# A change to a kernel

A Trainium2 kernel in raw Bass. Each change is traced through the code before it is run; then its result is given, and at the end why.

## The inputs

From the reference program:

~~~python
D_MODEL = 1024
BATCH = 1
SEQ = 128
DEPTH = 1
DEC_BATCH = 1
DEC_SEQ = 1024
PAST_LEN = 128
GRID_W = 64
H_A = 8
N_A = 64
D_A = H_A * N_A
H_B = 8
N_B = 64
D_B = H_B * N_B
LORA_W = 64
LORA_A = 64
LORA_G = 128
D_A_COLS = 3 * D_A + LORA_W + LORA_A + LORA_G
D_IN = D_A_COLS + 3 * D_B
WIN_R = 8
WIN_C = 16
N_EXPERTS = 16
EC_FACTOR = 2
D_EXPERT = 2816
RMS_EPS = 1e-6
GN_EPS = 64e-5
ATTN_SCALE = N_B ** -0.5
NEG_INF = -1e30
kernel_name = 'hybrid_rwkv7_natten_ec_diffusion_step'
_drawn_inputs = setup_inputs
def setup_inputs(seed: int = 0) -> dict:
    key = jax.random.key(seed)
    ks = jax.random.split(key, 40)
    nrm = lambda i, shape, s: jax.random.normal(ks[i], shape, jnp.float32) * s
    return {
        'x_prompt': nrm(0, (BATCH, SEQ, D_MODEL), 1.0),
        'x_sample': nrm(1, (DEC_BATCH, DEC_SEQ, D_MODEL), 1.0),
        'cache_na_k': nrm(2, (DEC_BATCH, DEPTH, PAST_LEN, H_B, N_B), 1.0),
        'cache_na_v': nrm(3, (DEC_BATCH, DEPTH, PAST_LEN, H_B, N_B), 1.0),
        'state_rwkv': nrm(4, (DEC_BATCH, DEPTH, 2, H_A, N_A, N_A), 0.5),
        'c': nrm(5, (DEC_BATCH, D_MODEL), 1.0),
        'c_ctx': nrm(6, (D_MODEL,), 1.0),
        'final_norm_g': 1.0 + nrm(7, (D_MODEL,), 0.05),
        'norm1_g': 1.0 + nrm(8, (DEPTH, D_MODEL), 0.05),
        'norm2_g': 1.0 + nrm(9, (DEPTH, D_MODEL), 0.05),
        'w_mod': nrm(10, (DEPTH, D_MODEL, 6 * D_MODEL), D_MODEL ** -0.5),
        'b_mod': nrm(11, (DEPTH, 6 * D_MODEL), 0.01),
        'w_in': nrm(12, (DEPTH, D_MODEL, D_IN), D_MODEL ** -0.5),
        'mu_prev': jax.random.uniform(ks[13], (DEPTH, D_A_COLS), jnp.float32, 0.0, 0.5),
        'mu_next': jax.random.uniform(ks[14], (DEPTH, D_A_COLS), jnp.float32, 0.0, 0.5),
        'w0': nrm(15, (DEPTH, 2, D_A), 0.5),
        'w_up': nrm(16, (DEPTH, 2, LORA_W, D_A), LORA_W ** -0.5),
        'a0': nrm(17, (DEPTH, 2, D_A), 0.5),
        'a_up': nrm(18, (DEPTH, 2, LORA_A, D_A), LORA_A ** -0.5),
        'g_up': nrm(19, (DEPTH, LORA_G, D_A), LORA_G ** -0.5),
        'k_k': 0.85 + nrm(20, (DEPTH, D_A), 0.05),
        'k_a': 1.0 + nrm(21, (DEPTH, D_A), 0.05),
        'r_k': nrm(22, (DEPTH, H_A, N_A), 0.1),
        'gn_g': 1.0 + nrm(23, (DEPTH, D_A), 0.05),
        'gn_b': nrm(24, (DEPTH, D_A), 0.01),
        'rpb': nrm(25, (DEPTH, H_B, 2 * WIN_R - 1, 2 * WIN_C - 1), 0.1),
        'w_out': nrm(26, (DEPTH, D_MODEL, D_MODEL), D_MODEL ** -0.5),
        'router': nrm(27, (DEPTH, D_MODEL, N_EXPERTS), D_MODEL ** -0.5),
        'e_gate': nrm(28, (DEPTH, N_EXPERTS, D_MODEL, D_EXPERT), D_MODEL ** -0.5),
        'e_up': nrm(29, (DEPTH, N_EXPERTS, D_MODEL, D_EXPERT), D_MODEL ** -0.5),
        'e_down': nrm(30, (DEPTH, N_EXPERTS, D_EXPERT, D_MODEL), D_EXPERT ** -0.5),
    }
def setup_inputs(seed=0):
    import zlib
    import numpy as np
    out = dict(_drawn_inputs(seed))
    spreads = {}
    factors = {'state_rwkv': 6.437, 'b_mod': 2.846, 'gn_g': 2.879, 'gn_b': 23.551, 'rpb': 3.77}
    for name, (base, spread) in spreads.items():
        noise = np.random.default_rng([zlib.crc32(name.encode()), seed]).standard_normal(out[name].shape)
        drawn = base * np.exp(spread * noise) if base else spread * noise
        out[name] = __import__('jax').numpy.asarray(drawn.astype(out[name].dtype))
    for name, factor in factors.items():
        out[name] = (out[name] * factor).astype(out[name].dtype)
    return out
~~~

## The kernel

This version passes the check below. Parts that the changes do not touch are left out, as marked.

~~~python
from contextlib import ExitStack
import concourse.bass as bass
from concourse import mybir
F32 = mybir.dt.float32
BF16 = mybir.dt.bfloat16
I32 = mybir.dt.int32
U32 = mybir.dt.uint32
ALU = mybir.AluOpType
ACT = mybir.ActivationFunctionType
AX = mybir.AxisListType
P = 128
D = 1024
KD = D // P
NS = 1024
NP = 128
NT = NS + NP
TILES = NT // P
CH = 64
CHUNKS = NT // CH
HEADS = 8
HN = 64
DA = HEADS * HN
PAIRS = HEADS // 2
# ... lines 24 to 38 left out
DECAY = 0.6065306597126334
# ... lines 40 to 42 left out
SH1, SC1, GT1, SH2, SC2, GT2 = range(6)
AHEAD = 4
RAW_WIDTH, SAMPLE, PROMPT = NT + 3, 1, NS + 2
# ... lines 46 to 51 left out
        self.bank = [ctx.enter_context(nc.psum_tensor(f"bank{i}", [P, 512], F32)) for i in range(8)]
    def sb(self, name, shape, dt=F32, ctx=None):
        return (ctx or self.ctx).enter_context(self.nc.sbuf_tensor(name, shape, dt))
    def sem(self, name):
        self.sems.append(self.nc.alloc_semaphore(name))
        return self.sems[-1]
# ... lines 58 to 66 left out
    def __init__(self, eng, sem, chip=None):
        self.eng, self.sem, self.base, self.count, self.chip = eng, sem, 0, 0, chip
# ... lines 69 to 82 left out
    return bass.AP(tensor=ap.tensor, offset=row * P, ap=[[P, n], [1, P]])
def head(K, A):
# ... lines 85 to 91 left out
    with ctx:
        def sb(name, shape, dt=F32):
            return K.sb("h_" + name, shape, dt, ctx=ctx)
        def sem(name):
            return K.sem("h_" + name)
# ... lines 97 to 107 left out
        xt = [sb(f"x{i}", [P, D]) for i in range(TILES)]
# ... lines 109 to 111 left out
        bank = K.bank
        rows_in, bias_in, bias_0 = sem("rows_in"), sem("bias_in"), sem("bias_zeroed")
        w_in = [sem(f"w_in{i}") for i in range(WB)]
        x_in = [sem(f"x_in{i}") for i in range(TILES)]
# ... lines 116 to 120 left out
        sq_ok, ms_ok, rt_ok, rc_ok, xn_ok = (sem(n) for n in ("sumsq", "meansq", "root", "recip", "xn_ok"))
# ... lines 122 to 127 left out
        with nc.Block() as block:
            @block.sync
            def _(sp):
# ... lines 131 to 137 left out
                for i in range(TILES):
                    src = A["x_sample"][0, i * P:(i + 1) * P, :] if i < 8 else A["x_prompt"][0, :, :]
                    sp.dma_start(xt[i][:, :], src).then_inc(x_in[i], 16)
# ... lines 141 to 147 left out
                for i in range(2):
                    c = (BLK + i) * P
                    sp.dma_start(K.wblk[i][:, :, :], w_in_v[:, :, c:c + P]).then_inc(wl_in[i], 16)
# ... lines 151 to 156 left out
                sp.dma_start(K.wblk[0][:, :, :], w_in_v[:, :, DA:DA + P]).then_inc(wk_in, 16)
                slabs(GROUPS * KD - 2, GROUPS * KD)
                for g in range(GROUPS):
                    sp.wait_ge(mod_ok, g + 1)
                    for j in range(CT):
                        part, k = 2 * g + j // 2, 4 * (j % 2)
# ... lines 163 to 196 left out
            def _(act):
                for name, row, n, src in (
# ... lines 199 to 203 left out
                    act.dma_start(vrows[row:row + n, :], rows_view(A[name], n, src)).then_inc(rows_in, 16)
                act.wait_ge(vec_ok, 1)
                nc.scalar.activation(sig[:, :], K.vecT[:, V_C:V_C + 16], ACT.Sigmoid).then_inc(sig_ok, 1)
                def squares(i):
                    act.wait_ge(x_in[i], 16)
                    nc.scalar.activation(junk[i % 2][:, :], xt[i][:, :], ACT.Square,
                                         accum_out=ss[:, 0, i:i + 1]).then_inc(sq_ok, 1)
# ... lines 211 to 221 left out
                act.wait_ge(a_ok, TILES)
                for k in range(4, 8):
                    for s, at, n in ((0, 0, NS), (1, NS, NP)):
                        last = nc.scalar.activation(K.hT[:, k, at:at + n], K.hT[:, k, at:at + n], ACT.Identity,
                                                    scale=K.s1[:, k, s:s + 1], bias=K.modT[:, SH1 * 8 + k, s:s + 1])
# ... lines 227 to 236 left out
            def _(dve):
# ... lines 238 to 246 left out
                def normalise(i):
                    dve.wait_ge(sq_ok, i + 1)
                    V.tensor_scalar(ss[:, 2, i:i + 1], ss[:, 0, i:i + 1], 1.0 / D, EPS, ALU.mult,
                                    ALU.add).then_inc(ms_ok, 1)
# ... lines 251 to 255 left out
                    V.tensor_scalar(xn[i % 2][:, :], xt[i][:, :], ss[:, 3, i:i + 1], None, ALU.mult).then_inc(xn_ok, 1)
                def biased(g):
                    dve.wait_ge(mm_ok, g + 1)
                    V.tensor_tensor(mod[:, g, :], bank[6 + g % 2][:, :], bias[:, g, :], ALU.add).then_inc(mod_ok, 1)
# ... lines 260 to 275 left out
                dve.wait_ge(d_ok, TILES)
# ... lines 277 to 314 left out
            def _(pe):
                pe.wait_ge(rows_in, 16 * 14)
# ... lines 317 to 360 left out
def rwkv(K, A):
# ... lines 362 to 369 left out
    with ctx:
        def sb(name, shape, dt=F32):
            return K.sb("r_" + name, shape, dt, ctx=ctx)
        HD, TABW = HEADS * (2 * WR - 1), P
        wblk = K.wblk
# ... lines 375 to 398 left out
        Z, U, S, SK, ST = (sb(n, [P, 2, HN]) for n in ("Z", "U", "S", "SK", "ST"))
        HS = [slice(h * HN, (h + 1) * HN) for h in range(2)]
        bank = K.bank
        def sem(name):
            return K.sem("r_" + name)
# ... lines 404 to 411 left out
        sq_ok, norm_ps, nroot_ok, nrs_ok = (sem(n) for n in ("ksq_ok", "norm_psum", "norm_root", "norm_recip"))
# ... lines 413 to 442 left out
        with nc.Block() as block:
            @block.sync
            def _(sp):
# ... lines 446 to 455 left out
                def receptance_weights(p):
                    sp.dma_start(wblk[1][:, :, :], w_in_v[:, :, p * P:(p + 1) * P]).then_inc(w_in[1], 16)
# ... lines 458 to 464 left out
                sp.dma_start(bass.AP(tensor=K.dram["spread"].tensor, offset=0,
                                     ap=[[TABW, HD], [HD * TABW, GRID], [1, TABW]]),
                             prow[:, :].unsqueeze(1).broadcast_to([HD, GRID, TABW])).then_inc(spread_ok, 16)
                for p in range(PAIRS):
# ... lines 469 to 472 left out
                    sp.dma_start(wblk[0][:, :, :], w_in_v[:, :, p * P + 2 * DA:p * P + 2 * DA + P]).then_inc(w_in[0], 16)
# ... lines 474 to 480 left out
                    else:
                        for i in range(2):
                            c = ACOLS + (2 - i) * DA
                            sp.dma_start(wblk[i][:, :, :], w_in_v[:, :, c:c + P]).then_inc(w_in[i], 16)
# ... lines 485 to 490 left out
                sp.wait_ge(w_in[0], 16 * (2 * PAIRS))
                sp.wait_ge(w_in[1], 16 * (PAIRS + 1))
            @block.tensor
            def _(pe):
# ... lines 495 to 545 left out
                for p in range(PAIRS):
# ... lines 547 to 568 left out
                    pe.wait_ge(sq_ok, p + 1)
# ... lines 570 to 777 left out
                pe.wait_ge(w_in[0], 16 * (2 * PAIRS))
# ... lines 779 to 785 left out
            def _(act):
                def copy_raw(first):
                    for c, (at, m) in enumerate(PIECES):
                        dst = at + SAMPLE if at < NS else PROMPT
# ... lines 790 to 802 left out
                def finish(p):
# ... lines 804 to 806 left out
                    nc.scalar.activation(rs[0:96, :], bank[0][0:96, 0:THIRD], ACT.Sqrt, bias=K.eps[0:96, 2:3],
                                         scale=1.0 / HN).then_inc(root_ok, 1)
                for p in range(PAIRS):
                    pv, pc = pv2[p % 2], pc2[p % 2]
                    def block_piece(i, c):
# ... lines 812 to 817 left out
                        dst = at + SAMPLE if at < NS else PROMPT
# ... lines 819 to 821 left out
                    def decays(d):
# ... lines 823 to 827 left out
                        nc.scalar.activation(e12[:, d, :], mid[:, d, 1, :], ACT.Exp,
                                             scale=-DECAY).then_inc(exps_ok, 1)
# ... lines 830 to 847 left out
                    nc.scalar.activation(kk[:, :], k[:, :], ACT.Square, scale=pv[:, 10:11]).then_inc(sq_ok, 1)
# ... lines 849 to 879 left out
                    def state_U(j):
                        act.wait_ge(ups, p * STEPS + j + 1)
                        nc.scalar.activation(U[:, :, :].rearrange("p d n -> p (d n)"), bank[6][:, P:2 * P], ACT.Copy,
                                             scale=-1.0).then_inc(u_ok, 1)
# ... lines 884 to 891 left out
                    def PV_KV(g):
# ... lines 893 to 895 left out
                        for d in range(2):
                            for i in range(2):
                                c, n = chunk_of(d, 2 * g + i), 2 * d + i
                                last = nc.scalar.activation(KV[g % 2][:, d, i, :],
                                                            bank[1][:, 256 + n * HN:256 + (n + 1) * HN], ACT.Copy,
                                                            scale=e12[:, d, c:c + 1])
# ... lines 902 to 921 left out
            def _(pool):
                pool.memset(prow[:, :], 0.0).then_inc(prow_ok, 1)
                for p in range(PAIRS):
# ... lines 925 to 931 left out
                    nc.gpsimd.tensor_tensor(kds[:, :], kds[:, :], aa[:, :], ALU.add).then_inc(kds_ok, 1)
            @block.vector
            def _(dve):
# ... lines 935 to 950 left out
                def constants(p):
# ... lines 952 to 956 left out
                    V.tensor_scalar(pc[:, 3:4], pv[:, 11:12], -1.0, 1.0, ALU.mult, ALU.add).then_inc(pv_ok, 1)
# ... lines 958 to 965 left out
                def finish(p):
# ... lines 967 to 970 left out
                    V.tensor_tensor(t0[:, :], t0[:, :], t1[:, :], ALU.add).then_inc(y_sum, 1)
# ... lines 972 to 997 left out
                    V.tensor_tensor(K.yA[:, p, :], kk[:, :], kds[:, :], ALU.add).then_inc(pair_ok, 1)
# ... lines 999 to 1003 left out
                def cumulated(p, d):
# ... lines 1005 to 1018 left out
                    if d:
                        V.tensor_tensor(t0[:, :], t1[:, :], sig[:, :], ALU.add).then_inc(exps_in, 1)
# ... lines 1021 to 1025 left out
                for p in range(PAIRS):
# ... lines 1027 to 1070 left out
                    def masked(g, d):
                        dve.wait_ge(mm, p * (2 * GR) + 2 * g + d + 1)
                        V.tensor_tensor(M[g % 3][:, d, :, :, :].rearrange("p i q t -> p (i q) t"),
                                        bank[d][:, :].rearrange("p (n t) -> p n t", t=P),
                                        K.causal[:, d, :, :].rearrange("p q t -> p (q t)").unsqueeze(1)
                                        .broadcast_to([P, 4, P]), ALU.mult).then_inc(m_ok, 1)
# ... lines 1077 to 1093 left out
                    def added(g, lev):
                        for d in range(2):
# ... lines 1096 to 1101 left out
                            V.tensor_tensor(TW[g % 2][:, d, a:2, :, :].rearrange("p a i t -> p (a i t)"),
                                            TW[g % 2][:, d, a:2, :, :].rearrange("p a i t -> p (a i t)"),
                                            bank[4 + d][:, a * P:2 * P], ALU.add).then_inc(tw_ok, 1)
                    def state_Z(j):
# ... lines 1106 to 1109 left out
                        V.tensor_tensor(Z[:, :, :], bank[6][:, 0:P].rearrange("p (d n) -> p d n", n=HN),
                                        PV[g % 2][:, :, i, :], ALU.add).then_inc(z_ok, 1)
                    def state_ahead(j):
# ... lines 1113 to 1116 left out
                        for d in range(2):
                            c = chunk_of(d, j)
                            last = V.scalar_tensor_tensor(SK[:, d, :], S[:, d, :], e12[:, d, c:c + 1],
                                                          KV[g % 2][:, d, i, :], ALU.mult, ALU.add)
                        last.then_inc(sk_ok, 1)
                    def state_S(j):
# ... lines 1123 to 1130 left out
                        for d in range(2):
                            c = chunk_of(d, j)
                            last = V.scalar_tensor_tensor(S[:, d, :], bank[6][:, 2 * P + d * HN:2 * P + (d + 1) * HN],
                                                          e12[:, d, c:c + 1], SK[:, d, :], ALU.mult, ALU.add)
                        last.then_inc(s_ok, 1)
                    eye = K.idc[:, :].unsqueeze(1).broadcast_to([P, 2, CH])
# ... lines 1137 to 1181 left out
def attention(K, A):
# ... lines 1183 to 1194 left out
    NU = len(units)
    ALL = PAIRS * NU
    TURNS = (0, 1, 2, 5)
    HS = [slice(h * HN, (h + 1) * HN) for h in range(2)]
    with ctx:
        def sb(name, shape, dt=F32):
            return K.sb("t_" + name, shape, dt, ctx=ctx)
        def sem(name):
            return K.sem("t_" + name)
        wblk = K.wblk + [sb("wq", [P, KD, P])]
        q, k = ([sb(f"{n}{i}", [P, NT]) for i in range(2)] for n in "qk")
        v = sb("v", [P, NT])
        vtok = [sb(f"vtok{i}", [P, TILES, P]) for i in range(2)]
# ... lines 1208 to 1216 left out
        st = sb("stats", [P, 3, 2 * NU])
        bank = K.bank
# ... lines 1219 to 1221 left out
        proj, t_ps, t_ok = sem("proj"), sem("tok_psum"), sem("tok_ok")
        q_ok, k_ok, v_ok = sem("q_ok"), sem("k_ok"), sem("v_ok")
        kv_st = sem("kv_stored")
        g_chain = sem("pool_chain")
        s_ps, s_ok, m_ok, e_ok = sem("score_psum"), sem("score_ok"), sem("max_ok"), sem("exp_ok")
# ... lines 1227 to 1232 stand in the diff
            return bank[(3, 4, 5, 0, 1, 2, 3, 4, 5)[n]] if p == 0 else bank[7]
        def turn_bank(p, u):
            return bank[6] if p == 0 and u in (1, 5) else bank[7]
        def count(p, per, i):
            return p * per + i
        with nc.Block() as block:
            @block.sync
            def _(sp):
                def weights(p, b):
                    c = ACOLS + (2, 1, 0)[b] * DA + p * P
                    sp.dma_start(wblk[b][:, :, :], w_in_v[:, :, c:c + P]).then_inc(w_in[b], 16)
# ... lines 1244 to 1249 left out
                def tables(p):
                    sv = bass.AP(tensor=K.dram["spread"].tensor, offset=GRID - 1,
# ... lines 1252 to 1257 left out
                def stores(p):
                    sp.wait_ge(t_ok, count(p, 4, 4))
                    sp.dma_start(A["new_v"].rearrange("a b t h n -> (a b t) (h n)")[:, p * P:(p + 1) * P],
                                 vtok[p % 2][:, TILES - 1, :]).then_inc(kv_st, 16)
# ... lines 1262 to 1267 left out
                for p in range(1, PAIRS):
                    for b in range(3):
                        sp.wait_ge(proj, count(p - 1, 9, 3 * b + 3))
# ... lines 1271 to 1277 left out
                        sp.wait_ge(o_ok, NU * (p - 1))
                    tables(p)
                    cache_values(p)
                    if p == 1:
                        wv = A["w_out"].rearrange("l (k p) n -> p (l k) n", p=P)
# ... lines 1283 to 1288 stand in the diff
            def _(pool):
                link = Link(pool, g_chain)
                for p in range(PAIRS):
                    tb, t9 = tab[p % 2], tab9[p % 2]
                    pool.wait_ge(tab_in[p % 2], 64 * (p // 2 + 1))
# ... lines 1294 to 1313 left out
            def _(pe):
                def piece(p, n, chunks):
# ... lines 1316 to 1329 left out
                    for kc in chunks:
                        last = nc.tensor.matmul(piece_bank(p, n)[:, 0:m], wblk[b][:, kc, :], K.hT[:, kc, at:at + m],
                                                start=(kc == 0), stop=(kc == KD - 1))
                    if chunks[-1] == KD - 1:
                        last.then_inc(proj, 1)
                def out_half(u, chunks):
                    i, j = divmod(u - 1, 2)
                    if chunks[0] == 0:
                        if u == 1:
                            pe.wait_ge(wo_in, 32)
                            pe.wait_ge(t_ok, 4 * PAIRS)
                            pe.wait_ge(q_ok, 3 * PAIRS)
                        else:
                            pe.wait_ge(half_ok, u - 1)
                        if j == 0:
                            pe.wait_ge(o_ok, (PAIRS - 1) * NU + i + 1)
                    for kc in chunks:
                        y = K.yA[:, kc, i * P:(i + 1) * P] if kc < PAIRS else K.yB[:, kc - PAIRS, i * P:(i + 1) * P]
# ... lines 1348 to 1351 left out
                def token_major(p, u):
# ... lines 1353 to 1362 left out
                    for i, t in enumerate(range(4 * u, min(4 * u + 4, TILES))):
# ... lines 1364 to 1432 left out
                pe.sem_inc(proj, 3)
# ... lines 1434 to 1462 left out
            def _(act):
                def keys(p, c):
                    at, m = PIECES[c]
                    act.wait_ge(proj, count(p, 9, 4 + c))
                    nc.scalar.activation(k[p % 2][:, at:at + m], piece_bank(p, 3 + c)[:, 0:m], ACT.Copy).then_inc(k_ok, 1)
                def token_major(p, u):
                    act.wait_ge(t_ps, count(p, 4, TURNS.index(u) + 1))
                    src = turn_bank(p, u)
# ... lines 1471 to 1473 left out
                    elif u == 2:
                        nc.scalar.activation(vtok[p % 2][:, TILES - 1, :], src[:, 0:P], ACT.Copy)
                        nc.scalar.activation(ck[p % 2][:, :], src[:, P:2 * P], ACT.Copy).then_inc(t_ok, 1)
                    else:
                        if p:
                            act.wait_ge(kv_st, 32 * p)
                        nc.scalar.activation(kout[:, :], src[:, 0:P], ACT.Copy).then_inc(t_ok, 1)
# ... lines 1481 to 1483 left out
                def exponentials(U, h):
# ... lines 1485 to 1488 left out
                    nc.scalar.activation(pr[U % 2][h][:, 0:n], s[h][:, 0:n], ACT.Exp, bias=st[:, 0, i:i + 1],
                                         accum_out=st[:, 1, i:i + 1]).then_inc(e_ok, 1)
# ... lines 1491 to 1495 left out
                def normalised(U, h):
                    i, n = 2 * (U % NU) + h, width(U)
                    act.wait_ge(r_ok, 2 * U + h + 1)
                    nc.scalar.activation(pr[U % 2][h][:, 0:n], pr[U % 2][h][:, 0:n], ACT.Copy,
                                         scale=st[:, 2, i:i + 1]).then_inc(n_ok, 1)
# ... lines 1501 to 1512 left out
                for U in range(ALL):
                    p, u = divmod(U, NU)
                    turned(U, 0)
                    if U + 1 < ALL:
                        exponentials(U + 1, 0)
                    turned(U, 1)
                    if U + 1 < ALL:
                        exponentials(U + 1, 1)
                        normalised(U + 1, 0)
                    if p + 1 < PAIRS and 3 <= u < 6:
                        keys(p + 1, u - 3)
                    heads_out(U)
                    if U + 1 < ALL:
                        normalised(U + 1, 1)
                    if p + 1 < PAIRS and u in TURNS:
                        token_major(p + 1, u)
                    if p + 1 == PAIRS and u:
                        i, j = divmod(u - 1, 2)
                        act.wait_ge(half_ps, u)
                        nc.scalar.activation(K.x2[:, i, j * 512:(j + 1) * 512], bank[7][:, :], ACT.Copy)\
                          .then_inc(half_ok, 1)
            @block.vector
            def _(dve):
                V = nc.vector
                def values(p, c):
                    at, m = PIECES[c]
                    dve.wait_ge(proj, count(p, 9, 1 + c))
                    V.tensor_copy(v[:, at:at + m], piece_bank(p, c)[:, 0:m]).then_inc(v_ok, 1)
                def queries(p, c):
                    at, m = PIECES[c]
                    dve.wait_ge(proj, count(p, 9, 7 + c))
                    V.tensor_scalar(q[p % 2][:, at:at + m], piece_bank(p, 6 + c)[:, 0:m], SCALE, None, ALU.mult)\
                     .then_inc(q_ok, 1)
                def biased(U, h):
# ... lines 1547 to 1557 left out
                    else:
# ... lines 1559 to 1563 left out
                        V.tensor_tensor(out[:, P:P + 512], a[:, :], t[:, 0:512], ALU.add)
                        if nrows > WR:
                            V.tensor_tensor(out[:, P + 512:n], b[:, P:P + GRID], t[:, 512:576], ALU.add)
                        V.tensor_copy(out[:, 0:P], b[:, 0:P]).then_inc(s_ok, 1)
                    dve.wait_ge(s_ok, G + 1)
                    V.tensor_reduce(st[:, 0, i:i + 1], out[:, 0:n], AX.X, ALU.max, negate=True).then_inc(m_ok, 1)
# ... lines 1570 to 1578 left out
                def reciprocal(U, h):
                    i = 2 * (U % NU) + h
                    dve.wait_ge(e_ok, 2 * U + h + 1)
                    V.reciprocal(st[:, 2, i:i + 1], st[:, 1, i:i + 1]).then_inc(r_ok, 1)
# ... lines 1583 to 1590 left out
                for U in range(ALL):
                    p, u = divmod(U, NU)
                    if U + 1 < ALL:
                        biased(U + 1, 0)
                    turned(U, 0)
                    if U + 1 < ALL:
                        biased(U + 1, 1)
                    turned(U, 1)
                    if U + 1 < ALL:
                        reciprocal(U + 1, 0)
                    if p + 1 < PAIRS and u < 3:
                        values(p + 1, u)
                    elif p + 1 < PAIRS and u >= 6:
# ... lines 1604 to 1609 stand in the diff
    nc = K.nc
    ctx = ExitStack()
    with ctx:
        def sb(name, shape, dt=F32):
            return K.sb("o_" + name, shape, dt, ctx=ctx)
        def sem(name):
# ... lines 1616 to 1624 stand in the diff
        st = sb("stats", [P, 6, TILES])
        aff = [sb(f"aff{i}", [P, NE]) for i in range(2)]
        bank = K.bank
        row_in, x_in = sem("rows_in"), [sem(f"x_in{i}") for i in range(2)]
        v_chain, x2_ok, sq_ok, ms_ok, rt_ok, h2_ok = (sem(n) for n in ("dve_chain", "x2", "sumsq", "meansq", "root", "h2"))
# ... lines 1630 to 1636 stand in the diff
                sp.wait_ge(x2_ok, i + 1)
                dst = K.dram["ffn"][i * P:(i + 1) * P, :] if i < 8 else K.dram["ffnp"][:, :]
# ... lines 1639 to 1663 stand in the diff
                def product(i, j):
                    if i - 2 >= AHEAD:
                        pe.wait_ge(x2_ok, i - 1)
                    for kc in range(KD):
                        y = K.yA[:, kc, i * P:(i + 1) * P] if kc < PAIRS else K.yB[:, kc - PAIRS, i * P:(i + 1) * P]
                        last = nc.tensor.matmul(bank[2 * (i % 2) + j][:, :], y, wo[:, kc, j * 512:(j + 1) * 512],
# ... lines 1670 to 1672 left out
                def turned(i):
                    pe.wait_ge(h2_ok, i + 1)
                    if i:
                        pe.wait_ge(hta_ok, i)
                        pe.wait_ge(htv_ok, i)
                    for k in range(KD):
                        last = nc.tensor.transpose(bank[4 + k // 4][:, (k % 4) * P:(k % 4 + 1) * P],
                                                   h2[i % 2][:, k * P:(k + 1) * P], K.ident[:, :])
                    last.then_inc(h_ps, 1)
                def logits(i):
# ... lines 1683 to 1689 stand in the diff
                        last = nc.tensor.matmul(bank[6][:, 0:NE], h2T[:, k, :], router[:, k, :], start=(k == 0),
                                                stop=(k == KD - 1))
                    last.then_inc(l_ps, 1)
                def affinities(i):
                    pe.wait_ge(aff_ok, i + 1)
# ... lines 1695 to 1699 left out
                for i in range(TILES):
# ... lines 1701 to 1708 left out
                affinities(TILES - 1)
            @block.scalar
            def _(act):
                def exponentials(i):
                    act.wait_ge(max_ok, i + 1)
                    if i >= 2:
                        act.wait_ge(at_ps, i - 1)
                    nc.scalar.activation(aff[i % 2][:, :], bank[6][:, 0:NE], ACT.Exp, bias=st[:, 3, i:i + 1],
                                         accum_out=st[:, 4, i:i + 1]).then_inc(exp_ok, 1)
# ... lines 1718 to 1729 stand in the diff
                        affinities(i - 2)
# ... lines 1731 to 1736 stand in the diff
            @block.vector
# ... lines 1738 to 1758 stand in the diff
                def affinities(i):
                    dve.wait_ge(exp_ok, i + 1)
# ... lines 1761 to 1785 stand in the diff
    nc = K.nc
    ctx = ExitStack()
    with ctx:
        val = K.sb("k_val", [NE, TOK], ctx=ctx)
        idx = K.sb("k_idx", [NE, TOK], U32, ctx=ctx)
# ... lines 1791 to 1793 left out
        with nc.Block() as block:
            @block.sync
            def _(sp):
# ... lines 1797 to 1800 left out
                for dst, name in ((K.idxq, "idxq"), (K.gateq, "gateq")):
                    sp.dma_start(dst[:, :], bass.AP(tensor=K.dram[name].tensor, offset=0, ap=[[1, P], [P, 2]]),
# ... lines 1803 to 1824 left out
            def _(pe):
                pe.wait_ge(picked, 1)
                for j, src in enumerate((idxf, val)):
                    c = slice(j * NE, (j + 1) * NE)
                    nc.tensor.transpose(K.bank[0][:, c], src[:, 0:CAP], K.ident[0:NE, 0:NE])
                    last = nc.tensor.transpose(K.bank[1][0:CAPP, c], src[:, CAP:TOK], K.ident[0:NE, 0:NE])
                last.then_inc(turned, 1)
def experts(K, A):
# ... lines 1833 to 1839 left out
    with ctx:
        def sb(name, shape, dt=F32):
            return K.sb("e_" + name, shape, dt, ctx=ctx)
        def sem(name):
            return K.sem("e_" + name)
        wg = [sb(f"wg{i}", [P, KD, DUO * P]) for i in range(DEPTH)]
        wu = [sb(f"wu{i}", [P, KD, DUO * P]) for i in range(DEPTH)]
        wd = [sb(f"wd{i}", [P, DUO, D]) for i in range(DEPTH)]
        xe, xp = sb("xe", [P, D]), sb("xp", [P, D])
# ... lines 1849 to 1855 left out
        ye, yp = sb("ye", [P, D]), sb("yp", [P, D])
        gt2 = sb("gt2", [P, D])
        gt2p = sb("gt2p", [P, D])
        bank = K.bank
# ... lines 1860 to 1862 left out
        x_in, x_ps, xa_ok, xv_ok = sem("x_in"), sem("xT_psum"), sem("xT_act"), sem("xT_dve")
# ... lines 1864 to 1884 left out
        cell = lambda n: room[n // 2][:, (n % 2) * D:(n % 2 + 1) * D]
        fx = [cell(n) for n in range(TILES)]
        gf, fjunk = cell(TILES), [cell(TILES + 1), cell(TILES + 2)]
        fst = sb("final_stats", [P, 4, TILES + 1])
# ... lines 1889 to 1894 left out
        def part(e):
            return slice((e % 8) * CAPP, (e % 8 + 1) * CAPP)
        with nc.Block() as block:
            @block.sync
            def _(sp):
# ... lines 1900 to 1902 left out
                for e in range(NE):
                    for j in range(ND):
# ... lines 1905 to 1912 left out
                        if n == 1:
                            sp.dma_start(gt2[:, :], mod_row(K, GT2, 0)).then_inc(rows, 16)
                            sp.dma_start(gt2p[:, :], mod_row(K, GT2, 1)).then_inc(rows, 16)
# ... lines 1916 to 1930 left out
                sp.wait_ge(fy_st, 16 * (TILES - 1))
                sp.wait_ge(py_st, 16)
            @block.gpsimd
            def _(pool):
                def gather(e):
                    pool.indirect_dma_start(out=xe[:, :], out_offset=None, in_=K.dram["h2d"][:, :],
                                            in_offset=bass.IndirectOffsetOnAxis(ap=K.idx[:, e:e + 1], axis=0))\
                        .then_inc(x_in, 16)
# ... lines 1939 to 1942 left out
                def scatter_prompt(e):
                    if e:
                        K.hold(pool, scp, 16 * e)
                    pool.indirect_dma_start(out=K.dram["ffnp"][:, :],
                                            out_offset=bass.IndirectOffsetOnAxis(ap=K.idxp[:, e:e + 1], axis=0),
                                            in_=yp[part(e), :], in_offset=None, compute_op=ALU.add).then_inc(scp, 16)
# ... lines 1949 to 1955 left out
                for e in range(NE):
# ... lines 1957 to 1975 left out
                    pool.indirect_dma_start(out=K.dram["ffn"][:, :],
                                            out_offset=bass.IndirectOffsetOnAxis(ap=K.idx[:, e:e + 1], axis=0),
                                            in_=ye[:, :], in_offset=None, compute_op=ALU.add).then_inc(sc, 16)
# ... lines 1979 to 1986 left out
            def _(pe):
                def token(e, k):
                    if k == 0:
                        pe.wait_ge(x_in, 16 * e + 16)
# ... lines 1991 to 2090 left out
            def _(act):
# ... lines 2092 to 2108 left out
                def square(x, i):
                    if i > 1:
                        act.wait_ge(fsq_ok, min(i, 8) - 1)
                    return nc.scalar.activation(fjunk[i % 2], x, ACT.Square, accum_out=fst[:, 0, i:i + 1])
# ... lines 2113 to 2115 left out
                for e in range(NE):
                    for b in range(2, FB):
# ... lines 2118 to 2120 left out
                        if e == LASTE:
                            for i in SQUARES.get(b, ()):
# ... lines 2123 to 2125 left out
                                square(fx[i], i).then_inc(fsq_ok, 1)
# ... lines 2127 to 2134 left out
                for x, i, in_ok, sq, ms, rt in ((xe[:, :], 9, z_ok, zsq_ok, zms_ok, zrt_ok),
# ... lines 2136 to 2138 left out
                    square(x, i).then_inc(sq, 1)
# ... lines 2140 to 2142 left out
            def _(dve):
                V = nc.vector
                def tokens(e):
# ... lines 2146 to 2148 left out
                    V.tensor_copy(xT[e % 2][:, :, CAP:TOK], xpT[:, :, part(e)]).then_inc(xv_ok, 1)
# ... lines 2150 to 2165 left out
                def collect(e):
# ... lines 2167 to 2170 left out
                    V.tensor_copy(ypT[:, :, part(e)], yT[:, :, CAP:TOK]).then_inc(yc_ok, 1)
# ... lines 2172 to 2192 left out
                def mean_square(at, sq, value, ms):
                    dve.wait_ge(sq, value)
                    V.tensor_scalar(fst[:, 1, at], fst[:, 0, at], 1.0 / D, EPS, ALU.mult, ALU.add).then_inc(ms, 1)
# ... lines 2196 to 2199 left out
                def normed(x, i):
                    return V.scalar_tensor_tensor(x, x, fst[:, 3, i:i + 1], gf, ALU.mult, ALU.mult)
# ... lines 2202 to 2212 left out
                for e in range(NE):
                    for b in range(2, FB):
# ... lines 2215 to 2228 left out
                        if e == LASTE:
# ... lines 2230 to 2234 left out
                            for i in SCALES.get(b, ()):
                                normed(fx[i], i).then_inc(fy_ok, 1)
# ... lines 2237 to 2245 left out
                V.tensor_tensor(xe[:, :], xe[:, :], ye[:, :], ALU.add).then_inc(z_ok, 1)
# ... lines 2247 to 2251 left out
                normed(xe[:, :], 9).then_inc(zy_ok, 1)
                dve.wait_ge(f8_in, 16)
                for h in range(2):
                    n = slice(h * 512, (h + 1) * 512)
                    dve.wait_ge(pick_ps, h + 1)
                    last = V.tensor_tensor(fx[8][:, n], fx[8][:, n], bank[h][:, :], ALU.add)
# ... lines 2258 to 2261 left out
                normed(fx[8], 8).then_inc(py_ok, 1)
def trunk(nc, A):
    ctx = ExitStack()
    with ctx:
        K = Chip(nc, ctx)
        for name, shape in (("mod_rows", (96, P)), ("spread", (GRID, HEADS * (2 * WR - 1) * P)), ("h2d", (NS, D)),
                            ("h2p", (NP, D)), ("ffn", (NS, D)), ("ffnp", (NP, D)), ("gateq", (NE, CAPP))):
            K.dram[name] = nc.dram_tensor("scratch_" + name, shape, F32, kind="Internal").ap()
        K.dram["idxq"] = nc.dram_tensor("scratch_idxq", (NE, CAPP), U32, kind="Internal").ap()
        K.ident = K.sb("ident", [P, P])
        K.eps = K.sb("eps", [P, 3])
        K.vecT = K.sb("vecT", [P, V_ROWS])
        K.modT = K.sb("modT", [P, 16, 2])
        K.s1 = K.sb("s1", [P, KD, 2])
        K.affT = K.sb("affT", [NE, NT])
        K.idx = K.sb("idx", [P, NE], U32)
        K.idxp = K.sb("idxp", [CAPP, NE], U32)
        K.gate = K.sb("gate", [P, NE])
        K.gatep = K.sb("gatep", [CAPP, NE])
        K.idxq = K.sb("idxq", [P, 2], U32)
        K.gateq = K.sb("gateq", [P, 2])
        mixed = ExitStack()
        with mixed:
            big = K.sb("hT_x2", [P, KD * NT], ctx=mixed)
            K.hT = big[:, :].rearrange("p (k t) -> p k t", k=KD)
            K.x2 = big[:, :].rearrange("p (i n) -> p i n", i=TILES)
            K.yA = K.sb("yA", [P, PAIRS, NT], ctx=mixed)
            K.wblk = [K.sb(f"wblk{i}", [P, KD, P], ctx=mixed) for i in range(2)]
            scan = ExitStack()
            with scan:
# ... lines 2292 to 2299 left out
                K.wup = [K.sb(f"wup{d}", [P, P], ctx=scan) for d in range(2)]
                K.gup = K.sb("gup", [P, P], ctx=scan)
                head(K, A)
                K.next_stage()
                rwkv(K, A)
# ... lines 2305 to 2310 stand in the diff
            K.next_stage()
        topk(K, A)
        K.next_stage()
        experts(K, A)
_INS = ["x_prompt", "x_sample", "cache_na_k", "cache_na_v", "state_rwkv", "c", "c_ctx", "final_norm_g", "norm1_g",
        "norm2_g", "w_mod", "b_mod", "w_in", "mu_prev", "mu_next", "w0", "w_up", "a0", "a_up", "g_up", "k_k", "k_a",
        "r_k", "gn_g", "gn_b", "rpb", "w_out", "router", "e_gate", "e_up", "e_down"]
_OUTS = [("y_prompt", (1, NP, D)), ("y_sample", (1, NS, D)), ("new_k", (1, 1, NP, HEADS, HN)),
         ("new_v", (1, 1, NP, HEADS, HN)), ("new_s", (1, 1, 2, HEADS, HN, HN))]
def kernel(**inputs):
# ... lines 2321 to 2324 left out
    arrays, A = {}, {}
    for name in _INS:
        a = np.ascontiguousarray(inputs[name])
        arrays["in_" + name] = a
        A[name] = nc.dram_tensor("in_" + name, a.shape, mybir.dt.from_np(a.dtype), kind="ExternalInput").ap()
    for name, shape in _OUTS:
        A[name] = nc.dram_tensor("out_" + name, shape, F32, kind="ExternalOutput").ap()
# ... lines 2332 to 2334 left out
~~~

## The check

Each version is built for the chip and then run in the instruction-level simulator with its race detector on. The run must end, and the outputs must be finite and agree with the reference within bounds. A version can fail by a data race, a semaphore race, a deadlock, NaN or inf, wrong values, a read of memory that it has not written, or a refusal by the build. The simulator fills memory that was never written with NaN and refuses most reads of bytes that still belong to an earlier tile.

## Change 1, to the kernel above

~~~diff
--- before.py
+++ after.py
@@ -1227,6 +1227,7 @@
         r_ok, n_ok, pt_ps, pta_ok, ptv_ok = (sem(n) for n in ("recip_ok", "probs_ok", "PT_psum", "PT_act", "PT_dve"))
         o_ps, o_ok, wo_in = sem("O_psum"), sem("O_ok"), sem("wo_in")
         half_ps, half_ok = sem("out_half_psum"), sem("out_half_ok")
+        row_in, g2_in, s2_ok = sem("rows_in"), sem("norm_g_in"), sem("s2_ok")
         w_in_v = A["w_in"].rearrange("l (k p) n -> p (l k) n", p=P)
         L = HD * TABW
         def piece_bank(p, n):
@@ -1283,6 +1284,13 @@
                         for j in range(2):
                             sp.dma_start(K.wo[:, 4 * j:4 * j + 4, :], wv[:, 4 * j:4 * j + 4, :]).then_inc(wo_in, 16)
                 stores(PAIRS - 1)
+                sp.wait_ge(proj, 9 * PAIRS)
+                for x in range(2):
+                    sp.dma_start(K.x01[x], A["x_sample"][0, x * P:(x + 1) * P, :]).then_inc(row_in, 16)
+                    sp.dma_start(K.gt1[x], mod_row(K, GT1, x)).then_inc(row_in, 16)
+                sp.dma_start(K.first_s2, mod_row(K, SC2, 0)).then_inc(row_in, 16)
+                sp.dma_start(K.first_sh2, mod_row(K, SH2, 0)).then_inc(row_in, 16)
+                sp.dma_start(K.g2, bass.AP(tensor=A["norm2_g"].tensor, offset=0, ap=[[0, P], [1, D]])).then_inc(row_in, 16)
                 sp.wait_ge(kv_st, 32 * PAIRS)
                 sp.wait_ge(wo_in, 32)
             @block.gpsimd
@@ -1604,6 +1612,9 @@
                         queries(p + 1, u - 6)
                     if U + 1 < ALL:
                         reciprocal(U + 1, 1)
+                    if U == ALL - 2:
+                        dve.wait_ge(row_in, 16 * 7)
+                        V.scalar_tensor_tensor(K.first_s2, K.first_s2, 1.0, K.g2, ALU.add, ALU.mult)
 def mod_row(K, part, s, n=P):
     return bass.AP(tensor=K.dram["mod_rows"].tensor, offset=(2 * KD * part + s) * P, ap=[[0, n], [2 * P, KD], [1, P]])
 def output(K, A):
@@ -1616,9 +1627,10 @@
             return K.sem("o_" + name)
         wo = K.wo
         router = sb("router", [P, KD, NE])
-        gt1, s2, sh2 = (sb(n, [P, 2, D]) for n in ("gt1", "s2", "sh2"))
-        g2 = sb("g2", [P, D])
+        gt1 = K.gt1
+        s2, sh2 = (sb(n, [P, 2, D]) for n in ("s2", "sh2"))
         xt = [sb(f"x{i}", [P, D]) for i in range(2)]
+        router_in = sem("router_in")
         h2 = [sb(f"h2{i}", [P, D]) for i in range(2)]
         junk = sb("junk", [P, D])
         h2T = sb("h2T", [P, KD, P])
@@ -1630,7 +1642,7 @@
         o_ps, h_ps, hta_ok, htv_ok, l_ps, max_ok, exp_ok, aff_ok, at_ps, at_ok = (
             sem(n) for n in ("out_psum", "h2T_psum", "h2T_act", "h2T_dve", "logit_psum", "max", "exp", "aff", "affT_psum",
                              "affT"))
-        h2_st, z_st = sem("h2_stored"), sem("x2_stored")
+        h2_st, z_st = [sem(f"h2_stored{i}") for i in range(2)], sem("x2_stored")
         x2 = K.x2
         with nc.Block() as block:
             def store(sp, i):
@@ -1639,25 +1651,25 @@
                 sp.dma_start(dst, x2[:, i, :]).then_inc(z_st, 16)
                 sp.wait_ge(h2_ok, i + 1)
                 dst = K.dram["h2d"][i * P:(i + 1) * P, :] if i < 8 else K.dram["h2p"][:, :]
-                sp.dma_start(dst, h2[i % 2][:, :]).then_inc(h2_st, 16)
+                sp.dma_start(dst, h2[i % 2][:, :]).then_inc(h2_st[i % 2], 16)
             @block.sync
             def _(sp):
-                for s in range(2):
-                    for part, dst in ((GT1, gt1), (SC2, s2), (SH2, sh2)):
-                        sp.dma_start(dst[:, s, :], mod_row(K, part, s)).then_inc(row_in, 16)
-                sp.dma_start(g2[:, :], bass.AP(tensor=A["norm2_g"].tensor, offset=0, ap=[[0, P], [1, D]]))\
-                  .then_inc(row_in, 16)
                 sp.dma_start(router[:, :, :], A["router"].rearrange("l (k p) e -> p (l k) e", p=P))\
-                  .then_inc(row_in, 16)
+                  .then_inc(router_in, 16)
+                for i in (2, 3):
+                    sp.dma_start(xt[i % 2][:, :], A["x_sample"][0, i * P:(i + 1) * P, :]).then_inc(x_in[i % 2], 16)
+                sp.dma_start(s2[:, 0, :], K.first_s2).then_inc(row_in, 16)
+                sp.dma_start(sh2[:, 0, :], K.first_sh2).then_inc(row_in, 16)
+                sp.dma_start(s2[:, 1, :], mod_row(K, SC2, 1)).then_inc(row_in, 16)
+                sp.dma_start(sh2[:, 1, :], mod_row(K, SH2, 1)).then_inc(row_in, 16)
                 for i in range(TILES):
-                    if i >= 2:
-                        sp.wait_ge(x2_ok, i - 1)
-                    src = A["x_sample"][0, i * P:(i + 1) * P, :] if i < 8 else A["x_prompt"][0, :, :]
-                    sp.dma_start(xt[i % 2][:, :], src).then_inc(x_in[i % 2], 16)
-                    if i:
-                        store(sp, i - 1)
-                store(sp, TILES - 1)
-                sp.wait_ge(h2_st, 16 * TILES)
+                    if 2 <= i < TILES - 2:
+                        sp.wait_ge(x2_ok, i + 1)
+                        src = A["x_sample"][0, (i + 2) * P:(i + 3) * P, :] if i + 2 < 8 else A["x_prompt"][0, :, :]
+                        sp.dma_start(xt[i % 2][:, :], src).then_inc(x_in[i % 2], 16)
+                    store(sp, i)
+                for i in range(2):
+                    sp.wait_ge(h2_st[i], 16 * len(range(i, TILES, 2)))
                 sp.wait_ge(z_st, 16 * TILES)
             @block.tensor
             def _(pe):
@@ -1683,7 +1695,7 @@
                     pe.wait_ge(hta_ok, i + 1)
                     pe.wait_ge(htv_ok, i + 1)
                     if i == 0:
-                        pe.wait_ge(row_in, 16 * 8)
+                        pe.wait_ge(router_in, 16)
                     else:
                         pe.wait_ge(exp_ok, i)
                     for k in range(KD):
@@ -1718,12 +1730,16 @@
                 def affinities(i):
                     act.wait_ge(at_ps, i + 1)
                     nc.scalar.activation(K.affT[:, i * P:(i + 1) * P], bank[7][0:NE, 0:P], ACT.Copy).then_inc(at_ok, 1)
-                for i in range(TILES):
+                def square(i):
                     act.wait_ge(x2_ok, i + 1)
                     nc.scalar.activation(junk[:, :], x2[:, i, :], ACT.Square, accum_out=st[:, 0, i:i + 1])\
                       .then_inc(sq_ok, 1)
+                def root(i):
                     act.wait_ge(ms_ok, i + 1)
                     nc.scalar.activation(st[:, 2, i:i + 1], st[:, 1, i:i + 1], ACT.Sqrt).then_inc(rt_ok, 1)
+                square(0)
+                root(0)
+                for i in range(TILES):
                     if i:
                         exponentials(i - 1)
                     if i >= 2:
@@ -1731,6 +1747,10 @@
                     act.wait_ge(h_ps, i + 1)
                     nc.scalar.activation(h2T[:, 0:4, :].rearrange("p a b -> p (a b)"), bank[4][:, :], ACT.Copy)\
                       .then_inc(hta_ok, 1)
+                    if i + 1 < TILES:
+                        act.wait_ge(sq_ok, i + 1)
+                        square(i + 1)
+                        root(i + 1)
                 exponentials(TILES - 1)
                 affinities(TILES - 2)
                 affinities(TILES - 1)
@@ -1738,21 +1758,19 @@
             def _(dve):
                 V = nc.vector
                 link = Link(dve, v_chain)
-                dve.wait_ge(row_in, 16 * 8)
-                link(V.tensor_scalar(s2[:, :, :], s2[:, :, :], 1.0, None, ALU.add))
-                link(V.tensor_tensor(s2[:, :, :], s2[:, :, :], g2[:, :].unsqueeze(1).broadcast_to([P, 2, D]), ALU.mult))
                 def residual(i):
                     s = 0 if i < 8 else 1
                     if i < AHEAD:
-                        last = V.tensor_tensor(x2[:, i, :], x2[:, i, :], gt1[:, s, :], ALU.mult)
+                        last = V.tensor_tensor(x2[:, i, :], x2[:, i, :], gt1[s], ALU.mult)
                     else:
                         dve.wait_ge(o_ps, i - AHEAD + 1)
                         for j in range(2):
                             c = slice(j * 512, (j + 1) * 512)
-                            last = V.tensor_tensor(x2[:, i, c], bank[2 * (i % 2) + j][:, :], gt1[:, s, c], ALU.mult)
+                            last = V.tensor_tensor(x2[:, i, c], bank[2 * (i % 2) + j][:, :], gt1[s][:, c], ALU.mult)
                     link(last)
-                    dve.wait_ge(x_in[i % 2], 16 * (i // 2 + 1))
-                    V.tensor_tensor(x2[:, i, :], x2[:, i, :], xt[i % 2][:, :], ALU.add).then_inc(x2_ok, 1)
+                    if i >= 2:
+                        dve.wait_ge(x_in[i % 2], 16 * (i // 2))
+                    V.tensor_tensor(x2[:, i, :], x2[:, i, :], K.x01[i] if i < 2 else xt[i % 2][:, :], ALU.add).then_inc(x2_ok, 1)
                 def maximum(i):
                     dve.wait_ge(l_ps, i + 1)
                     V.tensor_reduce(st[:, 3, i:i + 1], bank[6][:, 0:NE], AX.X, ALU.max, negate=True).then_inc(max_ok, 1)
@@ -1761,25 +1779,37 @@
                     link(V.reciprocal(st[:, 1, i:i + 1], st[:, 4, i:i + 1]))
                     V.tensor_scalar(aff[i % 2][:, :], aff[i % 2][:, :], st[:, 1, i:i + 1], None,
                                     ALU.mult).then_inc(aff_ok, 1)
-                for i in range(TILES):
-                    s = 0 if i < 8 else 1
-                    residual(i)
-                    if i:
-                        maximum(i - 1)
+                def mean(i):
                     dve.wait_ge(sq_ok, i + 1)
                     V.tensor_scalar(st[:, 1, i:i + 1], st[:, 0, i:i + 1], 1.0 / D, EPS, ALU.mult, ALU.add)\
                      .then_inc(ms_ok, 1)
+                def normed(i):
+                    s = 0 if i < 8 else 1
                     dve.wait_ge(rt_ok, i + 1)
                     link(V.reciprocal(st[:, 5, i:i + 1], st[:, 2, i:i + 1]))
                     if i >= 2:
-                        dve.wait_ge(h2_st, 16 * (i - 1))
-                    link(V.scalar_tensor_tensor(h2[i % 2][:, :], x2[:, i, :], st[:, 5, i:i + 1], s2[:, s, :], ALU.mult,
+                        dve.wait_ge(h2_st[i % 2], 16 * (i // 2))
+                    if i == 2:
+                        dve.wait_ge(row_in, 16 * 4)
+                        link(V.scalar_tensor_tensor(s2[:, 1, :], s2[:, 1, :], 1.0, K.g2, ALU.add, ALU.mult))
+                    scale, shift = (K.first_s2, K.first_sh2) if i < 3 else (s2[:, s, :], sh2[:, s, :])
+                    link(V.scalar_tensor_tensor(h2[i % 2][:, :], x2[:, i, :], st[:, 5, i:i + 1], scale, ALU.mult,
                                                 ALU.mult))
-                    V.tensor_tensor(h2[i % 2][:, :], h2[i % 2][:, :], sh2[:, s, :], ALU.add).then_inc(h2_ok, 1)
+                    V.tensor_tensor(h2[i % 2][:, :], h2[i % 2][:, :], shift, ALU.add).then_inc(h2_ok, 1)
+                residual(0)
+                mean(0)
+                for i in range(TILES):
+                    normed(i)
+                    if i:
+                        maximum(i - 1)
+                    if i + 1 < TILES:
+                        residual(i + 1)
                     if i:
                         affinities(i - 1)
                     dve.wait_ge(h_ps, i + 1)
                     V.tensor_copy(h2T[:, 4:8, :].rearrange("p a b -> p (a b)"), bank[5][:, :]).then_inc(htv_ok, 1)
+                    if i + 1 < TILES:
+                        mean(i + 1)
                 maximum(TILES - 1)
                 affinities(TILES - 1)
 def topk(K, A):
@@ -2305,6 +2335,8 @@
                 K.next_stage()
             K.yB = K.sb("yB", [P, PAIRS, NT], ctx=mixed)
             K.wo = K.sb("wo", [P, KD, D], ctx=mixed)
+            K.gt1 = [w[:, :, :].rearrange("p a b -> p (a b)") for w in K.wblk]
+            K.x01, K.first_s2, K.first_sh2, K.g2 = [K.x2[:, 4 + i, :] for i in range(2)], K.x2[:, 6, :], K.x2[:, 7, :],                 K.x2[:, 8, :]
             attention(K, A)
             K.next_stage()
             output(K, A)
~~~

### Trace

1. The hunks in order.
- Attention semaphores: adds `row_in`, `g2_in`, `s2_ok`.
- Attention sync: after `proj >= 9 * PAIRS`, seven DMAs into `K.x01`, `K.gt1`, `K.first_s2`, `K.first_sh2`, `K.g2`.
- Attention vector: at `U == ALL - 2`, waits on `row_in` and scales `first_s2`.
- Output allocations: `gt1` becomes a view, the `g2` buffer goes, `router_in` appears.
- Output semaphores: `h2_st` becomes two.
- Output sync: new load and store order.
- Output tensor: `logits(0)` waits on `router_in`.
- Output scalar: `square(i + 1)` and `root(i + 1)` move to the end of trip i.
- Output vector: rotated loop with `mean`, `normed`, `residual(i + 1)`.
- Trunk: views of `wblk` and of `x2` slots 4 to 8.

2. Views and shapes. `wblk[i]` is [128, 8, 128], which flattens to [128, 1024], one `gt1` row. `x2` has 9 slots of 1024: `x01` takes 4 and 5, `first_s2` 6, `first_sh2` 7, `g2` 8. The assignment has four targets and four values. `mod_row` gives [128, 8, 128] against a [128, 1024] destination, the same pairing `gt2[:, :]` uses. No buffer is added in attention, and output loses three rows of D, so space does not grow.

3. Do the early DMAs overwrite `hT` or `wblk` while a projection reads them? Each piece ends in `last.then_inc(proj, 1)`, nine per pair, with `pe.sem_inc(proj, 3)` supplying part of the count in lines partly left out. The last pair's `queries(3, 2)` waits for `count(3, 9, 9)` = 36, the same value as the new wait, so 36 is reached and marks the last of all pieces. TensorE matmuls complete in program order, as the Trainium skill's tensor engine page states. All reads of `hT` and both weight blocks are then over. The early `x2` writes are for u = 1..8 with i = 0..3, so slots 4 to 8 are untouched.

4. Can the wait at `U == ALL - 2` block for ever? With the nine units that the halves and the `u >= 6` queries imply, U is 34, p = 3, u = 7. Projections of pair 3 run during p = 2, and `stores(3)` waits for `t_ok` = 16, given by the turns of p = 2. The sync queue therefore reaches the seven DMAs without needing vector work after U = 34. The count 7 * 16 = 112 is two `x01`, two `gt1` and three more. The full sum is waited for, so partial DMA increments cannot satisfy it early.

5. Is scaled `first_s2` complete before the next stage's DMA reads it? The instruction carries no increment, and `s2_ok` is never used. Vector trips for U = 35 follow on a strict FIFO queue with increments of their own, which the tensor queue consumes before the block ends. `next_stage` separates the blocks; its body is left out. The formula is (s2 + 1) * g2, as before, with an immediate scalar. The 112 wait also covers `gt1` and `x01` for the output stage.

6. Output loads. Tiles 2 and 3 go into `xt[0]` and `xt[1]`, each semaphore reaching 16. At trip 2, sync waits `x2_ok >= 3` and loads tile 4 into `xt[0]`, which residual(2) has finished reading. Trip 6 waits for 7 and loads the prompt, tile 8. `residual(i)` waits `16 * (i // 2)`: tile 2 needs 16, tile 4 needs 32, tile 8 needs 64 after loads 2, 4, 6, 8. Tile 7 needs 48 after 3, 5, 7. Each later load follows an `x2_ok` that already required the earlier one, so no two fill one count.

7. Stores. `normed(2)` needs `h2_st[0] >= 16`, store 0. `normed(8)` needs 64: stores 0, 2, 4, 6. `normed(7)` needs 48: 1, 3, 5. The final waits are 80 and 64, for five and four stores. The next store on a parity requires the `h2_ok` whose normed waited for the previous one.

8. Do the slots of `x2` get reused too early? Slot 4 is read at residual(0) and written at residual(4). Slot 5 pairs residual(1) with residual(5). Slots 6 and 7 serve `normed` for i < 3, and slot 8 is read in normed(2). The DMAs copying slots 6 and 7 into `s2[:, 0]` and `sh2[:, 0]` must finish before residual(6) and (7). `row_in >= 64` in normed(2) covers all four output DMAs, long before. It also covers `s2[:, 1]` before its scaling and all rows used from i = 3. The link orders the scaled row before its later reader.

9. Scalar and vector order for trip 0. Vector does residual(0), then mean(0) after square(0); root(0) lets normed(0) raise `h2_ok`. PE turns tile 0. Vector does residual(1), waits `h_ps`, copies, and mean(1) waits `sq_ok >= 2`. Scalar copies its half, waits `sq_ok >= 1`, does square(1) after `x2_ok >= 2`, already given, then root(1). No cycle. Middle trip 4: normed(4) uses root(4) from scalar trip 3; maximum(3) needs logits(3), released by the copies of trip 3. exponentials(3) follows maximum(3), then affinities(3). The last trip skips the i + 1 calls, with `maximum(8)` and `affinities(8)` after it.

10. Does residual(i + 1) now precede something PE needs before the product for it? At i = 3, residual(4) needs `o_ps >= 1` before vector affinities(2) and the copy for tile 3. `product` waits `x2_ok >= i - 1` only for i >= 6, which permits product(i + 2) in trip i; at i = 4, product(6) needs 5, met by residual(4). A schedule two tiles ahead closes this. If product(i + 1) instead stood after PE affinities(i - 1), vector and PE would wait on each other. The deciding PE loop lines are left out, so this stays a residual risk, not a finding.

11. Other hazards. `square(i + 1)` rewrites `junk` after waiting for the previous square. `st[:, 1, i]` is overwritten in affinities(i) after root(i) was waited for. `h2[i % 2]` is rewritten after `h_ps` of tile i - 1, later than turned(i - 2). Bank 6 is rewritten only after `exp_ok >= i`. The banks of products are protected by `x2_ok`. The router read waits `router_in >= 16`, its single DMA.

12. Weighing. No printed line leaves a value unwritten, uncounted or unordered. The riskiest new access is the early write into `hT_x2` and `wblk`, closed by `sp.wait_ge(proj, 9 * PAIRS)`. The copy out of slots 6 and 7 is closed by `dve.wait_ge(row_in, 16 * 4)`. The remaining doubt is a hang through the unseen PE product order. The forecast is a pass.

Verdict before the run: it passes the check (chance of passing: 77 in 100).

### Result

The version passed the check. It also gave the right result on a Trainium2 chip.

## Why change 1 passed

A near version failed with a semaphore race:

~~~text
SemaphoreRace: DVE (I-19188) waits for semaphore $121 o_h2_stored >= 16, which can be met by SP (I-18682) (incremented it to 16) and also by SP (I-18686) (incremented it to 32): on hardware the wait may pass after either.
~~~

From that version to this one:

~~~diff
--- before.py
+++ after.py
@@ -1643,5 +1643,5 @@
             sem(n) for n in ("out_psum", "h2T_psum", "h2T_act", "h2T_dve", "logit_psum", "max", "exp", "aff", "affT_psum",
                              "affT"))
-        h2_st, z_st = sem("h2_stored"), sem("x2_stored")
+        h2_st, z_st = [sem(f"h2_stored{i}") for i in range(2)], sem("x2_stored")
         x2 = K.x2
         with nc.Block() as block:
@@ -1652,5 +1652,5 @@
                 sp.wait_ge(h2_ok, i + 1)
                 dst = K.dram["h2d"][i * P:(i + 1) * P, :] if i < 8 else K.dram["h2p"][:, :]
-                sp.dma_start(dst, h2[i % 2][:, :]).then_inc(h2_st, 16)
+                sp.dma_start(dst, h2[i % 2][:, :]).then_inc(h2_st[i % 2], 16)
             @block.sync
             def _(sp):
@@ -1669,5 +1669,6 @@
                         sp.dma_start(xt[i % 2][:, :], src).then_inc(x_in[i % 2], 16)
                     store(sp, i)
-                sp.wait_ge(h2_st, 16 * TILES)
+                for i in range(2):
+                    sp.wait_ge(h2_st[i], 16 * len(range(i, TILES, 2)))
                 sp.wait_ge(z_st, 16 * TILES)
             @block.tensor
@@ -1788,5 +1789,5 @@
                     link(V.reciprocal(st[:, 5, i:i + 1], st[:, 2, i:i + 1]))
                     if i >= 2:
-                        dve.wait_ge(h2_st, 16 * (i - 1))
+                        dve.wait_ge(h2_st[i % 2], 16 * (i // 2))
                     if i == 2:
                         dve.wait_ge(row_in, 16 * 4)
~~~

The easiest place to break was the reuse of the two `h2` buffers. `normed(2)` overwrites `h2[0]` and must know that store 0 has finished reading it. Store 1 needs only `h2_ok >= 2`, and `normed(1)` waits for no store, so stores 0 and 1 can be in flight together.

The near version counted both on one semaphore. Its message says that `o_h2_stored >= 16` can be met by I-18682 or I-18686, likely the `h2` stores of tiles 0 and 1. This version uses `then_inc(h2_st[i % 2], 16)` and `wait_ge(h2_st[i % 2], 16 * (i // 2))`. On semaphore 0 the next increment comes from store 2, which waits for `h2_ok >= 3`, given only after `normed(2)` has waited for 16.

The DMA page of the Trainium skill states the rule: completion is not FIFO, and when two DMAs in flight share a semaphore, a wait that counts only the first can be met by the second.

The starting kernel also had one `h2_st` and `16 * (i - 1)`, and passed. There the load of tile 2 was issued between stores 0 and 1, and `residual(2)` waited for it first; likely this satisfied the checker. By the skill page, queue position is no completion order. Within one ring the write of that load does come after the read of store 0, but nothing is ordered across engines, so how far this protects `h2[0]` on a chip is open; not run. The new code issues that load before store 0.

The trace in hindsight. The forecast was right. Step 7 decided it: thresholds 16, 48 and 64, final waits 80 and 64, and the note that the next store on a parity follows the `normed` that waited. It did not say why a single semaphore would fail. Step 10 rested on the left-out PE loop, and step 5 partly on the unseen `next_stage` and on how the tensor queue uses the last vector results. The pass and the correct chip run settle the feared hang for this build, and show no fault from the unsignalled `first_s2` write.

To carry over. When loads are moved ahead of stores in a double-buffered loop, check for each wait on a DMA semaphore whether a later DMA on the same semaphore, which the wait does not count, can already be in flight. If it can, and its increment is not ordered after the counted ones, give each buffer slot its own semaphore.
